# A change to a kernel

A Trainium2 kernel in raw Bass. Each change is traced through the code before it is run; then its result is given, and at the end why.

## The inputs

From the reference program:

~~~python
D_MODEL = 1024
BATCH = 1
SEQ = 512
DEPTH = 2
CHUNK = 64
Q_BLOCK = 128
RMS_EPS = 1e-6
ROPE_THETA = 500000.0
MLA_ROPE_THETA = 10000.0
MACARON_WEIGHT = 0.5
N_MOD = 9
D_FF = 2816
FOX_HEADS = 8
FOX_HD = 64
FOX_GATE_BIAS = 3.0
DSA_HEADS = 8
DSA_HD = 64
DSA_ROT = DSA_HD // 4
IDX_HEADS = 4
IDX_HD = 64
IDX_ROT = IDX_HD // 4
DSA_TOPK_MAX = 256
MLA_HEADS = 8
MLA_NOPE = 128
MLA_ROPE = 64
MLA_V = 128
MLA_Q_LORA = 384
MLA_KV_LORA = 256
MLA_DOWN = MLA_Q_LORA + MLA_KV_LORA + MLA_ROPE
HYB_SIZES = (FOX_HEADS * FOX_HD, FOX_HEADS * FOX_HD, FOX_HEADS * FOX_HD, FOX_HEADS,
             DSA_HEADS * DSA_HD, DSA_HEADS * DSA_HD, DSA_HEADS * DSA_HD,
             IDX_HEADS * IDX_HD, IDX_HEADS, IDX_HD)
HYB_IN = sum(HYB_SIZES)
HYB_OUT = FOX_HEADS * FOX_HD + DSA_HEADS * DSA_HD
N_EVEN = (DEPTH + 1) // 2
N_ODD = DEPTH // 2
D_FF_2 = 4 * D_MODEL
EPS = 1e-6
NEG_BIG = -1e30
M_HEADS = 4
M_DIM = D_MODEL // 16
M_WIDTH = M_HEADS * M_DIM
M_CONV = 4
M_CHUNK = 128
def setup_inputs(seed=0):
    out = dict(first_inputs(seed))
    for name, value in second_inputs(seed + 1).items():
        if name != "x":
            out[name + "_2"] = value
    return out
def setup_inputs(seed=0):
    import zlib
    import numpy as np
    out = dict(_drawn_inputs(seed))
    spreads = {}
    factors = {'norm_g': 5.083,
     'fox_b_f': 3.504,
     'mla_q_norm': 8.0,
     'mla_kv_norm': 8.0,
     'mlstm_norm_g_2': 8.0,
     'diff_q_norm_g_2': 7.515,
     'diff_k_norm_g_2': 7.57,
     'diff_subln_g_2': 4.37,
     'hgrn_lb_param_2': 3.283,
     'hgrn_norm_g_2': 8.0}
    for name, (base, spread) in spreads.items():
        noise = np.random.default_rng([zlib.crc32(name.encode()), seed]).standard_normal(out[name].shape)
        drawn = base * np.exp(spread * noise) if base else spread * noise
        out[name] = __import__('jax').numpy.asarray(drawn.astype(out[name].dtype))
    for name, factor in factors.items():
        out[name] = (out[name] * factor).astype(out[name].dtype)
    return out
~~~

## The kernel

This version passes the check below. Parts that the changes do not touch are left out, as marked.

~~~python
import math
from contextlib import ExitStack
import numpy as np
import concourse.bass as bass
from concourse import mybir
F32 = mybir.dt.float32
F32R = mybir.dt.float32r
I32 = mybir.dt.int32
U32 = mybir.dt.uint32
ALU = mybir.AluOpType
ACT = mybir.ActivationFunctionType
AX = mybir.AxisListType
P = 128
T = 512
NB = T // P
D = 1024
DC = D // P
# ... lines 18 to 21 left out
DEPTH = 2
# ... lines 23 to 31 left out
DIFF_H = 4
RING = 4
# ... lines 34 to 46 left out
COFF2, NCONST2 = _offsets(CONSTS2)
# ... lines 48 to 59 left out
        for ch, per in chains:
# ... lines 61 to 74 left out
        self.it, self.per, self.base = None, 0, 0
    def enter(self, per):
        self.base, self.per = self.n, per
# ... lines 78 to 80 left out
        self.it = None
# ... lines 82 to 85 left out
class Place:
# ... lines 87 to 91 left out
        self.norm = self.sq = self.silu = self.tu = self.ur = 0
        self.rope = self.unit = self.prob = self.head = 0
        self.seen = {}
    def got(self, name, n=1):
        self.seen[name] = self.seen.get(name, 0) + n
        self.eng.wait_ge(self.sems(name), self.seen[name])
    def passed(self, name, n=1):
        self.seen[name] = self.seen.get(name, 0) + n
    def groups_taken(self):
        if self.group:
            self.eng.wait_ge(self.sems("lin_taken0"), (self.group + 1) // 2)
        if self.group > 1:
            self.eng.wait_ge(self.sems("lin_taken1"), self.group // 2)
    def chunk_final(self, c, per):
        g = self.group - DC // per + c // per
        if self.group:
            self.eng.wait_ge(self.sems(f"lin_taken{g % 2}"), g // 2 + 1)
# ... lines 109 to 112 left out
XQ, XK, XO, AQ, AK, HQ, HF, HG, GI, GF, XV, AV, HV, SP = 0, 2, 4, 6, 10, 14, 16, 18, 20, 21, 22, 24, 28, 30
def build(nc, x, small, consts, consts2, pos, adab, w, out):
    with ExitStack() as ctx:
        sems = {}
        def s(name):
            if name not in sems:
                sems[name] = ctx.enter_context(nc.semaphore(name))
            return sems[name]
# ... lines 121 to 130 left out
        big = sb("big", [P, 32, T])
        wk = sb("wk", [P, 6, T])
        tabs = sb("tabs", [P, 4, T])
        ring = sb("ring", [P, RING, SLAB])
        S = sb("S", [P, 2, T])
        E = sb("E", [P, 4, T])
# ... lines 137 to 146 left out
        rt = sb("rt", [P, T])
        rstd = sb("rstd", [P, T])
        sq = sb("sq", [P, 2, T])
        st = sb("st", [P, 64])
# ... lines 151 to 159 left out
        posi = big[:, 24, :].bitcast(I32)
        sqa = wk[:, 3, :]
        tmpf = tmp[:, :, :].rearrange("p a b -> p (a b)")
        cst2 = ada_in[:, :, :].rearrange("p a b -> p (a b)")
# ... lines 164 to 175 stand in the diff
            return sm[:, SOFF[name][0] + a:SOFF[name][0] + a + n]
        def blk(b):
            return slice(b * P, (b + 1) * P)
# ... lines 179 to 185 left out
        xv, av, hv = vals(XV, 256), vals(AV, T), vals(HV, 256)
# ... lines 187 to 210 left out
        def _(sp):
# ... lines 212 to 215 left out
            def load_ada(a, it):
                if a >= 2:
                    sp.wait_ge(s("ada_summed"), at(a - 1, it, RING))
                src = w["ada"][a] if isinstance(it, int) else w["ada"][it * RING + a]
# ... lines 220 to 223 left out
            for name, n, width, _, _ in ORDER:
                n_ada = beside(pl, name)
                if name == consts2_at:
                    sp.wait_ge(s("ada_summed"), N_ADA)
                    sp.dma_start(cst2[:, 0:NCONST2], consts2).then_inc(s("const2_in"), 16)
                def load(k, it):
# ... lines 230 to 232 left out
                    src = w[name][k] if isinstance(it, int) else w[name][it * RING + k]
                    sp.dma_start(ring[:, slab % RING, 0:width], src).then_inc(s(f"w_in{slab % RING}"), 16)
# ... lines 235 to 244 left out
        def _(pe):
            pl = Place(pe, s)
            def mm(o, lhsT, rhs, start=True, stop=True):
                return pe.matmul(o, lhsT=lhsT, rhs=rhs, start=start, stop=stop)
            def ada_sum(a, it):
                pe.wait_ge(s("ada_summed"), at(a + 1, it, RING))
# ... lines 251 to 257 stand in the diff
                def products(o, c, n_c, a, b):
                    passes = ((a[0], b[0]), (a[0], b[1]), (a[1], b[0])) if cut else ((a, b),)
                    for i, (x_, y_) in enumerate(passes):
                        last = mm(o, x_, y_, start=c == 0 and i == 0, stop=c == n_c - 1 and i == len(passes) - 1)
                    return last
                def body(k, it):
# ... lines 264 to 273 left out
                    def weights(cols):
# ... lines 275 to 280 left out
                    elif kind == "fm":
                        for c in range(width // 256):
                            for f in range(2):
                                last = products(LP[p][:, f, :], c, width // 256,
                                                weights(slice(c * 256 + f * P, c * 256 + f * P + P)), src(c))
                    else:
                        for b in range(NB):
                            for c in range(width // 256):
# ... lines 289 to 294 stand in the diff
                pl.slab += n
                pl.group += n
                pl.ada += n_ada
                pl.cut += n if cut else 0
            def square_sum(n, weights):
                if pl.norm:
                    pe.wait_ge(s("rt_ready"), pl.norm)
                for c in range(n):
                    pe.wait_ge(s("sq_ready"), pl.sq + c + 1)
                    mm(XB[0][:, :], weights, sq[:, c % 2, :], start=c == 0, stop=c == n - 1)\
                        .then_inc(s("sq_used"), 1)
# ... lines 306 to 312 stand in the diff
                    pl.sq += 1
                    pl.norm += 1
            def total_sum():
                if pl.norm:
                    pe.wait_ge(s("rt_ready"), pl.norm)
                pl.got("squares_summed")
                mm(XB[0][:, :], cc("ones"), sqa).then_inc(s("total_ready"), 1)
                pl.norm += 1
            def norm(high):
# ... lines 322 to 324 left out
                used = set()
                def src(c):
# ... lines 327 to 331 left out
            def hidden_src(n, per=1):
                first, high, low = pl.low, big_r[:, 0:n, :], big_r[:, n:2 * n, :]
                pl.low += n // per
                used = set()
                def src(c):
                    if c // per not in used:
                        used.add(c // per)
                        pe.wait_ge(s("h_cut"), first + c // per + 1)
                    return high[:, c, :], low[:, c, :]
                return src
            def ffn(up, down):
                src = norm(u_hi1)
                linear(up + "a", "fm", src)
                linear(down + "a", "down", hidden_src(FC // 2))
                linear(up + "b", "fm", src)
# ... lines 347 to 354 stand in the diff
                pl.rope += len(chunks)
            def attention(heads, score, val, hd, maps=1):
                per = P // hd
# ... lines 358 to 362 left out
                for n in range(n_units + 3):
                    if n < n_units:
                        hh, qb = divmod(n, NB)
                        for m in range(maps):
# ... lines 367 to 369 left out
                            score(hh, m, qb, XB[k % 2]).then_inc(s("scores_done"), 1)
                    if 0 <= n - 2 < n_units:
# ... lines 372 to 376 left out
                        src = wk[:, 4 + k % 2, :] if maps == 2 else E[:, k % 4, :]
# ... lines 378 to 406 left out
            src = norm(u_hi1)
# ... lines 408 to 413 left out
            def fox_score(hh, _, qb, bank):
                W = (qb + 1) * P
# ... lines 416 to 448 left out
            def mla_score(hh, _, qb, bank):
                W = (qb + 1) * P
# ... lines 451 to 455 left out
            linear("mlao", "fm", lambda c: u[:, c, :])
            ffn("gu11", "dn11")
            pe.wait_ge(s("const2_in"), 16)
            total_sum()
# ... lines 460 to 474 stand in the diff
                last.then_inc(s("a_cols"), 1)
                pl.got("conv_silu", 4)
                u0 = l * 4 * NB
# ... lines 478 to 485 left out
                for n in range(4 * NB + 1):
                    hh, b = divmod(n, NB)
                    if n < 4 * NB:
                        if b == 0:
                            if l * 4 + hh:
                                pe.wait_ge(s("g_taken"), l * 4 + hh)
                            mm(XB[0][:, :], cc("ident")[0:4, hh:hh + 1].to_broadcast([4, P]),
                               gate_row(slice(0, 4), 5)).then_inc(s("g_ready"), 1)
                        if u0 + n >= 2:
                            pe.wait_ge(s("ms_ready"), u0 + n - 1)
                        mm(XB[1 + n % 2][:, 0:T - b * P], big[half(hh), XK + hh // 2, blk(b)],
                           big[half(hh), XQ + hh // 2, b * P:T]).then_inc(s("mqk_done"), 1)
                    if n:
                        weighted(n - 1)
                pl.got("em_rows")
# ... lines 501 to 507 stand in the diff
                    for step in range(10):
                        pl.got("z_ready")
                        for j in range(2):
# ... lines 511 to 542 left out
                src = norm(u_hi2)
# ... lines 544 to 547 left out
        def _(act):
            pl = Place(act, s)
            def f(o, i, fn, **kw):
                return act.activation(o, i, fn, **kw)
            def rms(srcs, size):
                for c, src in enumerate(srcs):
                    if pl.sq + c >= 2:
                        act.wait_ge(s("sq_used"), pl.sq + c - 1)
                    f(sq[:, c % 2, :], src, ACT.Square).then_inc(s("sq_ready"), 1)
                pl.sq += len(srcs)
                act.wait_ge(s("sq_used"), pl.sq)
                if pl.norm:
# ... lines 560 to 580 stand in the diff
                act.wait_ge(s(f"w_in{slot}"), at(16 * (slab // RING + 1), it, 16))
                if q >= 2:
                    act.wait_ge(s("lin_done"), at(CUT_SLABS[q - 2][0] + 1, it, RING))
                f(w_hi[:, q % 2, 0:width], ring[:, slot, 0:width], ACT.Copy).then_inc(s("w_high"), 1)
            def layer(name, take=None, last=False):
                n = WIDTH[name][0]
                def body(k, it):
                    if take:
                        take(k, it)
                    high(pl.cut + k + 2, it)
                slab_loop(act, n - 2, body)
                for k in (n - 2, n - 1):
                    if take:
                        take(k, 0)
                    if not last:
                        high(pl.cut + k + 2)
                pl.slab += n
                pl.group += n
                pl.cut += n
            def high_input(dst, shift=None):
                for c in range(DC + 1):
                    if c < DC:
                        act.wait_ge(s("u_scaled"), pl.tu + c + 1)
                        if shift is not None:
                            f(u[:, c, :], u[:, c, :], ACT.Identity, bias=mod[:, shift + c:shift + c + 1])\
                                .then_inc(s("u_shifted"), 1)
                    if c:
                        if shift is not None:
# ... lines 609 to 622 stand in the diff
                pl.passed("sq_added", DC - 1)
                pl.got("total_ready")
                if pl.norm:
                    act.wait_ge(s("rstd_ready"), pl.norm)
                f(rt[:, :], XB[0][:, :], ACT.Sqrt, scale=1.0 / D, bias=cc("eps")).then_inc(s("rt_ready"), 1)
                pl.norm += 1
# ... lines 629 to 632 left out
            def ffn(l, j, up, down, per=1):
                first = up == "gu00"
                cut_at = () if first else (4, 6) if per == 2 else (7,)
# ... lines 636 to 639 left out
                for part in "ab":
                    g0, s0 = pl.group, pl.slab
                    def silu(k, it):
                        act.wait_ge(s("lin_done"), at(s0 + k + 1, it, RING))
                        p = (g0 + k) % 2
# ... lines 645 to 654 stand in the diff
                u0, p0 = pl.unit, pl.prob
                for n in range(n_units + 2):
                    if n < n_units:
                        W = (n % NB + 1) * P
                        for m in range(maps):
                            k = u0 + n * maps + m
                            act.wait_ge(s("smax_done"), k + 1)
                            if maps == 2:
                                if p0 + n >= 2:
                                    act.wait_ge(s("probs_done"), p0 + n - 1)
                            elif p0 + n >= 4:
                                act.wait_ge(s("transposed"), p0 + n - 3)
                            e = (2 * (p0 + n) + m) % 4 if maps == 2 else (p0 + n) % 4
                            f(E[:, e, 0:W], S[:, k % 2, 0:W], ACT.Exp, scale=scale, bias=stat[:, k % 4, 0:1],
                              accum_out=stat[:, k % 4, 1:2]).then_inc(s("exp_done"), 1)
                    if n >= 2:
                        k = p0 + n - 2
                        W = ((n - 2) % NB + 1) * P
                        act.wait_ge(s("transposed"), k + 1)
                        if k >= 2:
                            act.wait_ge(s("pv_done"), k - 1)
                        f(ET[:, k % 2, 0:W], XB[2 + k % 2][:, 0:W], ACT.Copy).then_inc(s("pt_done"), 1)
                pl.unit += n_units * maps
# ... lines 678 to 683 stand in the diff
            high(pl.cut + 1)
            layer("hyb")
            layer("hybv", last=True)
            def log_sigmoid_parts(row):
                pl.got("gate_abs")
                r = slice(0, row)
                f(gate_row(r, 2), gate_row(r, 2), ACT.Exp, scale=-1.0).then_inc(s("scalar_chain"), 1)
                pl.got("scalar_chain")
                f(gate_row(r, 2), gate_row(r, 2), ACT.Ln, bias=1.0).then_inc(s("gate_ln"), 1)
            log_sigmoid_parts(8)
            for n in range(3 * IDX_H):
# ... lines 695 to 697 left out
                W = (n // IDX_H + 2) * P
                f(S[:, n % 2, 0:W], XB[n % 2][:, 0:W], ACT.Relu, scale=0.125).then_inc(s("idx_relu"), 1)
# ... lines 700 to 713 left out
            skip("mlav")
            attention(MLA_H, 192.0 ** -0.5, P)
            skip("mlao")
# ... lines 717 to 746 stand in the diff
                    bias = tokw[:, 4 * b + hh:4 * b + hh + 1]
                    last = f(E[:, n % 4, 0:P], wk[:, 2 + n % 2, 0:P], ACT.Exp, bias=bias)
                    if b < NB - 1:
                        last = f(E[:, n % 4, P:T - b * P], wk[:, hh % 2, (b + 1) * P:T], ACT.Exp, bias=bias)
# ... lines 751 to 754 left out
                for cp in range(2):
                    f(big[:, HQ + cp, :], big[:, HQ + cp, :], ACT.Silu)
                    f(big[:, HG + cp, :], big[:, HG + cp, :], ACT.Silu)
                    f(wk[:, 4, :], big[:, HF + cp, :], ACT.Sigmoid, scale=-1.0).then_inc(s("scalar_chain"), 1)
# ... lines 759 to 762 left out
                    for step in range(1, 10):
# ... lines 764 to 766 left out
                        f(S[:, step % 2, :], wk[:, step % 2, :], ACT.Exp).then_inc(s("ex_ready"), 1)
# ... lines 768 to 783 left out
        def _(gp):
# ... lines 785 to 790 left out
            def layer(name, take=None, last=False):
                n = WIDTH[name][0]
                def body(k, it):
                    if take:
                        take(k, it)
                    rest(pl.cut + k + 2, it)
                slab_loop(gp, n - 2, body)
                for k in (n - 2, n - 1):
                    if take:
                        take(k, 0)
                    if not last:
                        rest(pl.cut + k + 2)
                pl.group += n
                pl.cut += n
            def skip(*names):
                pl.group += sum(WIDTH[x_][0] for x_ in names)
            def low_hidden(n, per):
                g0, first = pl.group, pl.low
                pl.low += n // per
                def take(k, it):
                    p = (g0 + k) % 2
                    gp.wait_ge(s("h_high"), at(first + k + 1, it, RING))
                    a = k * per
                    hi, lo = (slice(c, c + per) if isinstance(it, int) else bass.ds(it * per * RING + c, per)
                              for c in (a, n + a))
                    src = tmp[:, p, (2 - per) * T:2 * T].rearrange("p (a b) -> p a b", a=per)
                    gp.tensor_tensor(big_r[:, lo, :], src, big_r[:, hi, :].bitcast(F32), ALU.subtract)\
                        .then_inc(s("h_cut"), 1)
# ... lines 819 to 845 left out
            def turn(chunks, t):
                for i, c in enumerate(chunks):
                    k = pl.rope + i
                    if k >= 2:
                        gp.wait_ge(s("rope_done"), k - 1)
                    gp.wait_ge(s("rot_done"), k + 1)
                    gp.tensor_tensor(S[:, k % 2, :], big[:, c, :], t, ALU.mult).then_inc(s("rope_cos"), 1)
                pl.rope += len(chunks)
# ... lines 854 to 898 left out
        def _(dve):
            pl = Place(dve, s)
            link = Chain(dve, s("vector_chain"))
            tt, ts, stt = dve.tensor_tensor, dve.tensor_scalar, dve.scalar_tensor_tensor
            def ada_acc_(a, it):
# ... lines 904 to 906 left out
                for c in range(1, DC):
                    ins = stt(ada_acc[:, :], wv[:, c * 256:(c + 1) * 256], csil[:, c:c + 1], ada_acc[:, :],
# ... lines 909 to 922 left out
            def take(name, body):
                n = WIDTH[name][0]
                n_ada = beside(pl, name)
                def one(k, it):
                    dve.wait_ge(s("lin_done"), at(pl.slab + k + 1, it, RING))
                    body(k, it, (pl.group + k) % 2)
                    if n_ada == n or k < n_ada:
                        ada_take(UP0 + pl.ada + k, it)
                        a = UP0 + 1 + pl.ada + k
                        if a < N_ADA or not isinstance(it, int):
                            ada_acc_(a, it)
                slab_loop(dve, n, one, chains=[(link, DC - 1)] if n_ada == n else (),
                          peel=4 if pl.slab == 0 else n_ada if 0 < n_ada < n else None)
                pl.slab += n
                pl.group += n
                pl.ada += n_ada
# ... lines 939 to 941 left out
            def root(i=0):
                dve.wait_ge(s("rt_ready"), pl.norm + 1)
                pl.norm += 1
                dve.reciprocal(rstds[i % 2], rts[i % 2]).then_inc(s("rstd_ready"), 1)
                dve.wait_ge(s("rstd_ready"), pl.norm)
            def scale_in(dst, gains):
                root()
                for c in range(DC):
                    stt(dst[:, c, :], h[:, c, :], gains[:, c:c + 1], rstd[:, :], ALU.mult, ALU.mult)\
                        .then_inc(s("u_scaled"), 1)
# ... lines 952 to 964 left out
            def cut_hidden(k, it, p, first, per, product):
# ... lines 966 to 970 left out
                ts(big_r[:, dyn(big, k, it, per, per), :], o, 1.0, None, ALU.mult).then_inc(s("h_high"), 1)
            def hidden(k, it, p):
# ... lines 973 to 986 stand in the diff
                    link(ts(wk[:, 1, :], wk[:, 0, :], cc(freq), None, ALU.mult))
                    link(ts(wk[:, 2, :], wk[:, 1, :], 1 / (2 * math.pi), 0.25 * quarter, ALU.mult, ALU.add))
                    link(ts(wk[:, 2, :], wk[:, 2, :], MAGIC, None, ALU.add))
                    link(ts(wk[:, 2, :], wk[:, 2, :], MAGIC, None, ALU.subtract))
                    link(stt(wk[:, 1, :], wk[:, 2, :], -C1, wk[:, 1, :], ALU.mult, ALU.add))
                    link(stt(wk[:, 1, :], wk[:, 2, :], -C2, wk[:, 1, :], ALU.mult, ALU.add))
                    link(stt(wk[:, 1, :], wk[:, 2, :], -C3, wk[:, 1, :], ALU.mult, ALU.add))
# ... lines 994 to 999 stand in the diff
                    ada_acc_(UP0, 0)
                def add(k, it, p):
                    at_ = dyn(h, k, it, 1, 1)
                    o, g = h[:, at_, :], gate[:, at_]
                    stt(o, LP[p][:, 0:1, :], g, o, ALU.mult, ALU.add).then_inc(s(f"lin_taken{p}"), 1)
                for part in "ab":
                    take(up + part, hidden)
                    pl.silu += FC // 2
# ... lines 1008 to 1015 stand in the diff
            def residual(l, j, name):
                mod_gate(l, j, 1.0)
                def add(k, it, p):
                    for i in range(2):
                        c = 2 * k + i
                        ins = stt(h[:, c, :], LP[p][:, i, :], gate[:, c:c + 1], h[:, c, :], ALU.mult, ALU.add)
                    ins.then_inc(s(f"lin_taken{p}"), 1)
# ... lines 1023 to 1029 left out
            def tokens(dsts):
                def body(k, it, p):
                    ts(dsts[k], LPF[p].rearrange("p (t c) -> p t c", c=256), 1.0, None, ALU.mult)\
                        .then_inc(s(f"lin_taken{p}"), 1)
                return body
            def turn(chunks, t):
                for i, c in enumerate(chunks):
                    k = pl.rope + i
                    dve.wait_ge(s("rot_done"), k + 1)
                    link(tt(wk[:, k % 2, :], t, XB[1 + k % 2][:, :], ALU.mult))
                    dve.wait_ge(s("rope_cos"), k + 1)
                    tt(big[:, c, :], wk[:, k % 2, :], S[:, k % 2, :], ALU.add).then_inc(s("rope_done"), 1)
                pl.rope += len(chunks)
                dve.wait_ge(s("rope_done"), pl.rope)
            def attention(heads, scale, hd, mask, dst, maps=1, lam=None, beside=None):
                per = P // hd
# ... lines 1046 to 1050 left out
                for n in range(n_units + 3):
                    if n < n_units:
                        qb = n % NB
                        W = (qb + 1) * P
# ... lines 1055 to 1064 left out
                    if 1 <= n <= n_units:
                        i = n - 1
                        W = (i % NB + 1) * P
# ... lines 1068 to 1090 left out
            def log_sigmoid(src, rows, bias):
                link(ts(gate_row(rows, 0), src, bias, None, ALU.add))
                link(ts(gate_row(rows, 1), gate_row(rows, 0), 0.0, None, ALU.min))
                stt(gate_row(rows, 2), gate_row(rows, 0), -1.0, gate_row(rows, 0), ALU.mult, ALU.max).then_inc(s("gate_abs"), 1)
                pl.got("gate_ln")
                link(tt(gate_row(rows, 0), gate_row(rows, 1), gate_row(rows, 2), ALU.subtract))
            dve.wait_ge(s("const_in"), 80)
# ... lines 1098 to 1103 stand in the diff
            take("hyb", plain(0))
            take("hybv", tokens([fv[:, :, 0:256], fv[:, :, 256:512], dv[:, :, 0:256], dv[:, :, 256:512]]))
            turn(list(range(DQ, DQ + 8)) + [IQ, IQ + 1, IK], tabs[:, 0, :])
# ... lines 1107 to 1111 left out
            ts(gate_row(r8, 0), gate_row(r8, 1), -8.0, None, ALU.mult).then_inc(s("cum_ready"), 1)
            pl.got("iw_raw")
            link(ts(tokw[:, :], XB[3][:, 0:16], 0.5, None, ALU.mult))
            def causal(qb, W):
# ... lines 1116 to 1120 left out
            for qb in range(1, NB):
                W, sc = (qb + 1) * P, scores(qb)
                for i in range(IDX_H):
# ... lines 1124 to 1126 left out
                    if i == 0:
                        ins = ts(sc, S[:, n % 2, 0:W], iwc, None, ALU.mult)
                    else:
                        ins = stt(sc, S[:, n % 2, 0:W], iwc, sc, ALU.mult, ALU.add)
# ... lines 1131 to 1133 left out
            def select(r):
# ... lines 1135 to 1137 left out
                src = work if i else sc
# ... lines 1139 to 1163 left out
            for c0, n, name in ((CQ, 3, "q_norm"), (CKV, 2, "kv_norm")):
                root()
                for c in range(n):
                    ins = stt(big[:, c0 + c, :], big[:, c0 + c, :], sp_(name, c), rstd[:, :], ALU.mult, ALU.mult)
                ins.then_inc(s("latent_ready"), 1)
                pl.got("latent_ready")
            take("mlaq", plain(QN))
            take("mlak", plain(KN))
            take("mlav", tokens(mv))
            turn([KR] + list(range(QR, QR + 4)), tabs[:, 2, :])
# ... lines 1174 to 1236 stand in the diff
                link(dve.tensor_tensor_scan(gate_row(r4, 4), ones_row(r4), gate_row(r4, 0), 0.0,
                                            ALU.mult, ALU.add))
# ... lines 1239 to 1248 stand in the diff
                for n in range(4 * NB + 1):
                    if n < 4 * NB:
                        hh, b = divmod(n, NB)
                        if b == 0:
                            pl.got("g_ready")
                            dve.tensor_copy(wk[:, hh % 2, :], XB[0][:, :]).then_inc(s("g_taken"), 1)
# ... lines 1255 to 1257 left out
                    if n:
                        i = n - 1
                        hh, b = divmod(i, NB)
                        W = T - b * P
# ... lines 1262 to 1268 left out
                for cp in range(2):
                    pl.got("em_ready")
                    dve.tensor_copy(wk[:, 2, :], XB[3][:, :]).then_inc(s("em_taken"), 1)
# ... lines 1272 to 1280 left out
                for cp in range(2):
# ... lines 1282 to 1301 left out
                    for step in range(10):
                        if 1 <= step < 9:
                            exponents(step + 1)
                        for j in range(2):
# ... lines 1306 to 1311 left out
                            if step == 0:
                                ins = tt(ad, m, bk, ALU.mult)
                            elif step < 8:
                                ins = dve.copy_predicated(ad, m.bitcast(U32), bk)
                            elif step == 8:
                                dve.tensor_copy(tmp[:, j, 0:P], bank[:, 0:P])
                                ins = dve.tensor_copy(tmp[:, j, 640:768], bank[:, P:2 * P])
                            else:
                                ins = dve.tensor_copy(tmp[:, j, P:640], bank[:, :])
# ... lines 1321 to 1346 left out
def _const_table(lam):
# ... lines 1348 to 1387 left out
    inv = np.float32(500000.0) ** (-np.arange(half, dtype=np.float32) / half)
# ... lines 1389 to 1396 left out
    for cp in range(2):
# ... lines 1398 to 1409 left out
def kernel(**inp):
# ... lines 1411 to 1434 left out
    W = {"ada": np.concatenate([_fm(a["ada_w"][l]) for l in range(DEPTH)])}
# ... lines 1436 to 1464 left out
        for i, part in enumerate("ab"):
# ... lines 1466 to 1479 left out
        return nc.dram_tensor(name, arr.shape, mybir.dt.from_np(arr.dtype), kind="ExternalInput").ap()
# ... lines 1481 to 1486 left out
    got = r.results[0]["out"]
    return np.ascontiguousarray(got.transpose(1, 0, 2).reshape(D, T).T)[None]
~~~

## The check

Each version is built for the chip and then run in the instruction-level simulator with its race detector on. The run must end, and the outputs must be finite and agree with the reference within bounds. A version can fail by a data race, a semaphore race, a deadlock, NaN or inf, wrong values, a read of memory that it has not written, or a refusal by the build. The simulator fills memory that was never written with NaN and refuses most reads of bytes that still belong to an earlier tile.

## Change 1, to the kernel above

~~~diff
--- before.py
+++ after.py
@@ -164,12 +164,12 @@
         LP = [ctx.enter_context(nc.psum_tensor(f"LP{i}", [P, 2, T], F32)) for i in range(2)]
         XB = [ctx.enter_context(nc.psum_tensor(f"XB{i}", [P, T], F32)) for i in range(4)]
         LPF = [t[:, :, :].rearrange("p a b -> p (a b)") for t in LP]
-        rts, rstds = [rt[:, :], wk[:, 4, :]], [rstd[:, :], wk[:, 5, :]]
+        rts, rstds = [rt[:, :], cst2[:, NCONST2:NCONST2 + T]], [rstd[:, :], cst2[:, NCONST2 + T:NCONST2 + 2 * T]]
         def cc(name, a=0, n=None):
             t, (o, wd) = (cst, COFF[name]) if name in COFF else (cst2, COFF2[name])
             return t[:, o + a:o + (wd if n is None else a + n)]
         def gate_row(rows, i):
-            return tmpf[rows, i * T:(i + 1) * T] if i < 4 else tabs[rows, i - 4, :]
+            return tmpf[rows, i * T:(i + 1) * T] if i < 4 else tabs[rows, i - 2, :]
         def ones_row(rows, n=T):
             return cc("ones", 0, 1)[rows, :].to_broadcast([rows.stop - rows.start, n])
         def sp_(name, a=0, n=1):
@@ -251,7 +251,7 @@
                 for f in range(2):
                     last = mm(XB[3][:, f:f + 1], ada_acc[:, f * P:(f + 1) * P], cc("ones", 0, 1))
                 last.then_inc(s("ada_col"), 1)
-            def linear(name, kind, src):
+            def linear(name, kind, src, after=None):
                 n, width, _ = WIDTH[name]
                 n_ada = beside(pl, name)
                 cut = name in CUT
@@ -289,6 +289,8 @@
                                 last = products(LPF[p][:, b * 256:(b + 1) * 256], c, width // 256,
                                                 tokens_of(c, b), weights(slice(c * 256, (c + 1) * 256)))
                     last.then_inc(s("lin_done"), 1)
+                    if after:
+                        after(k)
                     if n_ada == n or k < n_ada:
                         ada_sum(UP0 + pl.ada + k, it)
                 slab_loop(pe, n, body, peel=4 if pl.slab == 0 else n_ada if 0 < n_ada < n else None)
@@ -306,7 +308,7 @@
                 pl.sq += n
                 pl.norm += 1
             def square_sums(n, weights):
-                for i in range(n):
+                for i in range(n) if isinstance(n, int) else n:
                     pe.wait_ge(s("rt_ready"), pl.norm - (i > 0))
                     pe.wait_ge(s("sq_ready"), pl.sq + 1)
                     mm(XB[i % 2][:, :], weights, sq[:, i % 2, :]).then_inc(s("sq_used"), 1)
@@ -347,8 +349,10 @@
                 if up == "gu10":
                     ada_sum(N_ADA - 1, 0)
                 linear(down + "b", "down", hidden_src(FC // 2))
-            def rotate(chunks, weights):
+            def rotate(chunks, weights, ready=None):
                 for i, c in enumerate(chunks):
+                    if ready:
+                        pl.got(ready)
                     if pl.rope + i >= 2:
                         pe.wait_ge(s("rope_done"), pl.rope + i - 1)
                     mm(XB[1 + (pl.rope + i) % 2][:, :], weights, big[:, c, :]).then_inc(s("rot_done"), 1)
@@ -460,15 +464,16 @@
             for l in range(DEPTH):
                 src = norm(u_hi2)
                 linear(f"in{l}", "fm", src)
-                linear(f"inv{l}", "tm", src)
-                square_sums(8, cc("blk64"))
-                pl.got("qk_normed", 8)
-                rotate(range(AQ, AQ + 8), cc("rot16"))
+                linear(f"inv{l}", "tm", src,
+                       after=lambda k: square_sums(range(2 * k, 2 * k + 2), cc("blk64")))
+                pe.wait_ge(s("rt_ready"), pl.norm)
+                rotate(range(AQ, AQ + 8), cc("rot16"), "qk_normed")
                 def diff_score(hh, m, qb, bank):
                     return mm(bank[:, 0:(qb + 1) * P], big[half(m), AQ + hh, blk(qb)],
                               big[half(m), AK + hh, 0:(qb + 1) * P])
                 attention(DIFF_H, diff_score, lambda hh, b: av[:, b, blk(hh)], P, maps=2)
                 square_sums(DIFF_H, cc("ones"))
+                pe.wait_ge(s("rt_ready"), pl.norm)
                 pl.got("gates_rows")
                 for b in range(NB):
                     last = mm(XB[3][:, 4 * b:4 * b + 4], gate_row(slice(0, 4), 3)[:, blk(b)], cc("ident")[0:4, 0:4])
@@ -501,7 +506,7 @@
                 for cp in range(2):
                     if cp:
                         pl.got("em_taken")
-                    mm(XB[3][:, :], cc("sel4", cp * P, P)[0:4, :], gate_row(slice(0, 4), 6)).then_inc(s("em_ready"), 1)
+                    mm(XB[3][:, :], cc("sel4", cp * P, P)[0:4, :], gate_row(slice(0, 4), 1)).then_inc(s("em_ready"), 1)
                     square_sum(1, cc("blk64"))
                 pl.got("em_taken")
                 for cp in range(2):
@@ -560,21 +565,24 @@
                     act.wait_ge(s("rstd_ready"), pl.norm)
                 f(rt[:, :], XB[0][:, :], ACT.Sqrt, scale=1.0 / size, bias=cc("eps")).then_inc(s("rt_ready"), 1)
                 pl.norm += 1
+            def square_one(i, src):
+                if pl.sq >= 2:
+                    act.wait_ge(s("sq_used"), pl.sq - 1)
+                f(sq[:, i % 2, :], src, ACT.Square).then_inc(s("sq_ready"), 1)
+                pl.sq += 1
+            def root_one(i, used, size):
+                act.wait_ge(s("sq_used"), used)
+                act.wait_ge(s("rstd_ready"), pl.norm - (i > 0))
+                f(rts[i % 2], XB[i % 2][:, :], ACT.Sqrt, scale=1.0 / size, bias=cc("eps"))\
+                    .then_inc(s("rt_ready"), 1)
+                pl.norm += 1
             def rms_each(srcs, size):
-                n = len(srcs)
+                n, sq0 = len(srcs), pl.sq
                 for i in range(n + 1):
                     if i < n:
-                        if pl.sq + i >= 2:
-                            act.wait_ge(s("sq_used"), pl.sq + i - 1)
-                        f(sq[:, i % 2, :], srcs[i], ACT.Square).then_inc(s("sq_ready"), 1)
+                        square_one(i, srcs[i])
                     if i:
-                        j = i - 1
-                        act.wait_ge(s("sq_used"), pl.sq + j + 1)
-                        act.wait_ge(s("rstd_ready"), pl.norm - (j > 0))
-                        f(rts[j % 2], XB[j % 2][:, :], ACT.Sqrt, scale=1.0 / size, bias=cc("eps"))\
-                            .then_inc(s("rt_ready"), 1)
-                        pl.norm += 1
-                pl.sq += n
+                        root_one(i - 1, sq0 + i, size)
             def high(q, it=0):
                 slab, width = CUT_SLABS[q]
                 slot = slab % RING
@@ -609,14 +617,17 @@
                             pl.got("u_shifted")
                         f(dst[:, c - 1, :], u[:, c - 1, :], ACT.Copy).then_inc(s("u_high"), 1)
                 pl.tu += DC
-            def hrms(per=1, cut_at=(7,)):
+            def hrms(per=1, cut_at=(7,), normed=False):
                 if pl.norm:
                     act.wait_ge(s("total_ready"), pl.seen.get("total_ready", 0))
                 for c in range(DC):
                     for j, chunk in enumerate(cut_at):
                         if chunk == c:
                             high(pl.cut + j)
-                    pl.chunk_final(c, per)
+                    if normed:
+                        act.wait_ge(s("u_scaled"), pl.tu - DC + c + 1)
+                    else:
+                        pl.chunk_final(c, per)
                     if c >= 3:
                         act.wait_ge(s("sq_added"), pl.seen.get("sq_added", 0) + c - 2)
                     f(sq[:, c % 2, :] if c else sqa, h[:, c, :], ACT.Square).then_inc(s("h_squared"), 1)
@@ -645,10 +656,11 @@
                         f(tmp[:, p, 0:T], LP[p][:, 0, :], ACT.Silu).then_inc(s("silu_done"), 1)
                     layer(up + part, silu)
                     pl.low += FC // 2
-                    if up + part == "gu00b":
-                        for i in range(4):
-                            pl.got("ang_ready")
-                            f(tabs[:, i, :], wk[:, 4 + i % 2, :], ACT.Sin).then_inc(s("tab_ready"), 1)
+                    if up + part == "gu11a":
+                        pl.got("lb_shifted")
+                        f(st[:, 22:26], st[:, 18:22], ACT.Exp).then_inc(s("lb_exp"), 1)
+                        pl.got("lam_dots")
+                        f(st[:, 46:50], st[:, 42:46], ACT.Exp).then_inc(s("lam_exp"), 1)
                     layer(down + part, last=part == "b")
             def attention(heads, scale, hd, maps=1):
                 n_units = heads * NB
@@ -678,6 +690,9 @@
                 pl.prob += n_units
             act.wait_ge(s("const_in"), 80)
             f(csil[:, :], sp_("cond", 0, DC), ACT.Silu).then_inc(s("cond_ready"), 1)
+            for i in range(4):
+                pl.got("ang_ready")
+                f(tabs[:, i, :], wk[:, 4 + i % 2, :], ACT.Sin).then_inc(s("tab_ready"), 1)
             ffn(0, 0, "gu00", "dn00")
             hrms()
             high_input(u_hi1, (3 * 1) * DC)
@@ -717,30 +732,38 @@
             ffn(1, 2, "gu11", "dn11", 2)
             hrms()
             pl.tu += DC
-            act.wait_ge(s("u_scaled"), 7 * DC)
-            pl.got("lb_shifted")
-            f(st[:, 22:26], st[:, 18:22], ACT.Exp).then_inc(s("lb_exp"), 1)
-            pl.got("lam_dots")
-            f(st[:, 46:50], st[:, 42:46], ACT.Exp).then_inc(s("lam_exp"), 1)
             for l in range(DEPTH):
-                hrms(cut_at=(7,) if l else ())
+                if l:
+                    hrms()
+                else:
+                    hrms(cut_at=(), normed=True)
                 high_input(u_hi2)
                 high(pl.cut + 1)
                 layer(f"in{l}")
-                layer(f"inv{l}", last=True)
+                log_sigmoid_parts(4)
                 pl.groups_taken()
-                rms_each([big[:, AQ + c, :] for c in range(8)], 64)
+                sq0 = pl.sq
+                for i in range(2):
+                    square_one(i, big[:, AQ + i, :])
+                def roots_and_conv(k):
+                    for i in (2 * k, 2 * k + 1):
+                        root_one(i, sq0 + i + 1, 64)
+                    pl.got("conv_raw")
+                    f(big[:, XQ + k, :], big[:, SP + k % 2, :], ACT.Silu).then_inc(s("conv_silu"), 1)
+                def beside_values(k, it):
+                    if k:
+                        roots_and_conv(k - 1)
+                        for i in (2 * k, 2 * k + 1):
+                            square_one(i, big[:, AQ + i, :])
+                layer(f"inv{l}", beside_values, last=True)
+                roots_and_conv(3)
                 attention(DIFF_H, 0.125, P, maps=2)
                 act.wait_ge(s("o_taken"), 4 + 4 + 8 + 4 * (l + 1))
                 rms_each([u[:, 2 + c, :] for c in range(DIFF_H)], P)
-                for c in range(4):
-                    pl.got("conv_raw")
-                    f(big[:, XQ + c, :], wk[:, c % 2, :], ACT.Silu).then_inc(s("conv_silu"), 1)
                 for c in range(2):
                     f(big[:, XO + c, :], big[:, XO + c, :], ACT.Sigmoid).then_inc(s("o_sigmoid"), 1)
-                log_sigmoid_parts(4)
                 pl.got("em_log")
-                f(gate_row(slice(0, 4), 6), gate_row(slice(0, 4), 6), ACT.Exp, scale=-1.0).then_inc(s("em_rows"), 1)
+                f(gate_row(slice(0, 4), 1), gate_row(slice(0, 4), 1), ACT.Exp, scale=-1.0).then_inc(s("em_rows"), 1)
                 for n in range(4 * NB):
                     hh, b = divmod(n, NB)
                     pl.got("g_diag")
@@ -973,14 +996,15 @@
                 dve.wait_ge(s("silu_done"), at(pl.silu + k + 1, it, RING))
                 cut_hidden(k, it, p, pl.low, 1, lambda o:
                            tt(o, tmp[:, p, 0:T].unsqueeze(1), LP[p][:, 1:2, :], ALU.mult))
-            def position_tables():
+            def position_table(i):
                 C1 = 6.28125
                 C2 = float(np.float32(2 * math.pi - C1).view(np.int32) & ~0xfff and
                            (np.array(2 * math.pi - C1, np.float32).view(np.int32) & np.int32(~0xfff)).view(np.float32))
                 C3 = 2 * math.pi - C1 - C2
                 MAGIC = 1.5 * 2 ** 23
-                link(dve.tensor_copy(wk[:, 0, :], posi))
-                for i, (freq, quarter) in enumerate((("invf16", 0), ("invf16", 1), ("invf64", 0), ("invf64", 1))):
+                if i == 0:
+                    link(dve.tensor_copy(wk[:, 0, :], posi))
+                for freq, quarter in ((("invf16", 0), ("invf16", 1), ("invf64", 0), ("invf64", 1))[i],):
                     o = 4 + i % 2
                     if i >= 2:
                         dve.wait_ge(s("tab_ready"), i - 1)
@@ -994,6 +1018,34 @@
                     link(ts(wk[:, 1, :], wk[:, 1, :], math.pi / 2 * quarter, -3.1415925, ALU.add, ALU.max))
                     ts(wk[:, o, :], wk[:, 1, :], 3.1415925, None, ALU.min).then_inc(s("ang_ready"), 1)
                     dve.wait_ge(s("ang_ready"), i + 1)
+            def second_block_constants():
+                dve.wait_ge(s("const2_in"), 16)
+                lb = sp_("lb", 0, 4)
+                link(tt(st[:, 16:18], lb[:, 0:2], lb[:, 2:4], ALU.max))
+                for l in range(DEPTH):
+                    ins = tt(st[:, 18 + 2 * l:20 + 2 * l], lb[:, 2 * l:2 * l + 2], st[:, 16:18], ALU.subtract)
+                ins.then_inc(s("lb_shifted"), 1)
+                pl.got("lb_exp")
+                link(tt(st[:, 26:28], st[:, 22:24], st[:, 24:26], ALU.add))
+                link(dve.reciprocal(st[:, 28:30], st[:, 26:28]))
+                for l in range(DEPTH):
+                    link(tt(st[:, 30 + 2 * l:32 + 2 * l], st[:, 22 + 2 * l:24 + 2 * l], st[:, 28:30], ALU.mult))
+                link(tt(st[:, 34:36], st[:, 30:32], st[:, 30:32], ALU.subtract))
+                link(tt(st[:, 36:38], st[:, 30:32], st[:, 32:34], ALU.add))
+                link(tt(st[:, 36:38], st[:, 36:38], st[:, 30:32], ALU.subtract))
+                link(ts(st[:, 38:42], st[:, 34:38], -1.0, 1.0, ALU.mult, ALU.add))
+                for l in range(DEPTH):
+                    for i in range(2):
+                        a = l * 256 + 128 * i
+                        link(dve.tensor_tensor_reduce(
+                            out=rt[:, 0:64], in0=cc("lam", a, 64), in1=cc("lam", a + 64, 64), scale=1.0,
+                            scalar=0.0, op0=ALU.mult, op1=ALU.add, accum_out=st[:, 42 + 2 * l + i:43 + 2 * l + i]))
+                dve.nop().then_inc(s("lam_dots"), 1)
+                pl.got("lam_exp")
+                for l in range(DEPTH):
+                    init = 0.8 - 0.6 * math.exp(-0.3 * l)
+                    link(tt(st[:, 50 + l:51 + l], st[:, 47 + 2 * l:48 + 2 * l], st[:, 46 + 2 * l:47 + 2 * l], ALU.subtract))
+                    link(ts(st[:, 50 + l:51 + l], st[:, 50 + l:51 + l], -init, None, ALU.add))
             def ffn(l, j, up, down):
                 mod_in(l, j)
                 if up == "gu00":
@@ -1008,8 +1060,8 @@
                     pl.low += FC // 2
                     if up + part == "gu10b":
                         ada_take(N_ADA - 1, 0)
-                    if up + part == "gu00b":
-                        position_tables()
+                    if up + part == "gu11a":
+                        second_block_constants()
                     if part == "a":
                         mod_gate(l, j, 0.5)
                     take(down + part, add)
@@ -1098,6 +1150,8 @@
             dve.wait_ge(s("cond_ready"), 1)
             for a in range(UP0):
                 ada_take(a, 0)
+                if a < 4:
+                    position_table(a)
             ffn(0, 0, "gu00", "dn00")
             pl.got("tab_ready", 4)
             mod_in(0, 1)
@@ -1174,63 +1228,13 @@
             attention(MLA_H, 192.0 ** -0.5, P, chunked, 0)
             residual(1, 1, "mlao")
             ffn(1, 2, "gu11", "dn11")
-            dve.wait_ge(s("const2_in"), 16)
             scale_in(h, sp_("final_g", 0, DC))
             dve.wait_ge(s("u_scaled"), pl.tu)
-            lb = sp_("lb", 0, 4)
-            link(tt(st[:, 16:18], lb[:, 0:2], lb[:, 2:4], ALU.max))
-            for l in range(DEPTH):
-                ins = tt(st[:, 18 + 2 * l:20 + 2 * l], lb[:, 2 * l:2 * l + 2], st[:, 16:18], ALU.subtract)
-            ins.then_inc(s("lb_shifted"), 1)
-            pl.got("lb_exp")
-            link(tt(st[:, 26:28], st[:, 22:24], st[:, 24:26], ALU.add))
-            link(dve.reciprocal(st[:, 28:30], st[:, 26:28]))
-            for l in range(DEPTH):
-                link(tt(st[:, 30 + 2 * l:32 + 2 * l], st[:, 22 + 2 * l:24 + 2 * l], st[:, 28:30], ALU.mult))
-            link(tt(st[:, 34:36], st[:, 30:32], st[:, 30:32], ALU.subtract))
-            link(tt(st[:, 36:38], st[:, 30:32], st[:, 32:34], ALU.add))
-            link(tt(st[:, 36:38], st[:, 36:38], st[:, 30:32], ALU.subtract))
-            link(ts(st[:, 38:42], st[:, 34:38], -1.0, 1.0, ALU.mult, ALU.add))
-            for l in range(DEPTH):
-                for i in range(2):
-                    a = l * 256 + 128 * i
-                    link(dve.tensor_tensor_reduce(
-                        out=wk[:, 0, 0:64], in0=cc("lam", a, 64), in1=cc("lam", a + 64, 64), scale=1.0,
-                        scalar=0.0, op0=ALU.mult, op1=ALU.add, accum_out=st[:, 42 + 2 * l + i:43 + 2 * l + i]))
-            dve.nop().then_inc(s("lam_dots"), 1)
-            pl.got("lam_exp")
-            for l in range(DEPTH):
-                init = 0.8 - 0.6 * math.exp(-0.3 * l)
-                link(tt(st[:, 50 + l:51 + l], st[:, 47 + 2 * l:48 + 2 * l], st[:, 46 + 2 * l:47 + 2 * l], ALU.subtract))
-                link(ts(st[:, 50 + l:51 + l], st[:, 50 + l:51 + l], -init, None, ALU.add))
             for l in range(DEPTH):
                 init = 0.8 - 0.6 * math.exp(-0.3 * l)
                 scale_in(u, sp_("norm1", l * DC, DC))
                 take(f"in{l}", plain(0))
-                take(f"inv{l}", tokens([xv[:, :, :], av[:, :, 0:256], av[:, :, 256:512], hv[:, :, :]]))
-                for i in range(8):
-                    root(i)
-                    stt(big[:, AQ + i, :], big[:, AQ + i, :], sp_("qn" if i < 4 else "kn", l), rstds[i % 2],
-                        ALU.mult, ALU.mult).then_inc(s("qk_normed"), 1)
-                    pl.got("qk_normed")
-                turn(range(AQ, AQ + 8), cc("diff_sin"))
-                attention(DIFF_H, 0.125, P, causal, 2, maps=2, lam=st[:, 50 + l:51 + l])
-                link(ts(st[:, 52:53], sp_("subln", l), 1.0 - init, None, ALU.mult))
-                for c in range(DIFF_H):
-                    root(c)
-                    link(stt(u[:, 2 + c, :], u[:, 2 + c, :], st[:, 52:53], rstds[c % 2], ALU.mult, ALU.mult))
-                for c in range(4):
-                    if c >= 2:
-                        pl.got("conv_silu")
-                    y, xx = wk[:, c % 2, :], big[:, XQ + c, :]
-                    tap = [sp_("conv", (l * 4 + c) * 4 + i) for i in range(4)]
-                    link(ts(y, xx, tap[3], None, ALU.mult))
-                    for d in (1, 2, 3):
-                        ins = stt(y[:, d:T], xx[:, 0:T - d], tap[3 - d], y[:, d:T], ALU.mult, ALU.add)
-                        if d < 3:
-                            link(ins)
-                    ins.then_inc(s("conv_raw"), 1)
-                pl.got("conv_silu", 2)
+                pl.groups_taken()
                 r4 = slice(0, 4)
                 log_sigmoid(big[0:4, GF, :], r4, sp_("gateb", 2 * l + 1)[0:4, :])
                 link(ts(gate_row(r4, 1), big[0:4, GI, :], sp_("gateb", 2 * l)[0:4, :], None, ALU.add))
@@ -1239,10 +1243,42 @@
                 link(tt(gate_row(r4, 3), gate_row(r4, 1), gate_row(r4, 4), ALU.subtract))
                 link(dve.tensor_tensor_scan(gate_row(r4, 2), gate_row(r4, 3), gate_row(r4, 3), 0.0,
                                             ALU.max, ALU.max))
-                link(tt(gate_row(r4, 6), gate_row(r4, 2), gate_row(r4, 4), ALU.add))
+                link(tt(gate_row(r4, 1), gate_row(r4, 2), gate_row(r4, 4), ALU.add))
                 dve.nop().then_inc(s("em_log"), 1)
                 link(ts(gate_row(r4, 5), gate_row(r4, 2), -1.0, None, ALU.mult))
                 dve.nop().then_inc(s("gates_rows"), 1)
+                def conv(c):
+                    if c >= 2:
+                        pl.got("conv_silu")
+                    y, xx = big[:, SP + c % 2, :], big[:, XQ + c, :]
+                    tap = [sp_("conv", (l * 4 + c) * 4 + i) for i in range(4)]
+                    link(ts(y, xx, tap[3], None, ALU.mult))
+                    for d in (1, 2, 3):
+                        ins = stt(y[:, d:T], xx[:, 0:T - d], tap[3 - d], y[:, d:T], ALU.mult, ALU.add)
+                        if d < 3:
+                            link(ins)
+                    ins.then_inc(s("conv_raw"), 1)
+                def norm_qk(i):
+                    root(i)
+                    stt(big[:, AQ + i, :], big[:, AQ + i, :], sp_("qn" if i < 4 else "kn", l), rstds[i % 2],
+                        ALU.mult, ALU.mult).then_inc(s("qk_normed"), 1)
+                    pl.got("qk_normed")
+                values = tokens([xv[:, :, :], av[:, :, 0:256], av[:, :, 256:512], hv[:, :, :]])
+                def values_and_others(k, it, p):
+                    values(k, it, p)
+                    conv(k)
+                    for i in range(2 * k - 2, 2 * k) if k else ():
+                        norm_qk(i)
+                take(f"inv{l}", values_and_others)
+                norm_qk(6)
+                norm_qk(7)
+                turn(range(AQ, AQ + 8), cc("diff_sin"))
+                attention(DIFF_H, 0.125, P, causal, 2, maps=2, lam=st[:, 50 + l:51 + l])
+                link(ts(st[:, 52:53], sp_("subln", l), 1.0 - init, None, ALU.mult))
+                for c in range(DIFF_H):
+                    root(c)
+                    link(stt(u[:, 2 + c, :], u[:, 2 + c, :], st[:, 52:53], rstds[c % 2], ALU.mult, ALU.mult))
+                pl.got("conv_silu", 2)
                 pl.got("a_cols")
                 link(dve.tensor_copy(tokw[:, :], XB[3][:, 0:16]))
                 u0 = l * 4 * NB
~~~

### Trace

Step 1, hunks in order.
- `rts`/`rstds`: the second slot moves from `wk[:, 4/5, :]` to `cst2` at `NCONST2`.
- `gate_row`: rows 4 and 5 move to `tabs` 2 and 3. Row 6 gives way to row 1 in `tmpf`.
- `linear` gains `after(k)`, `square_sums` takes a range, and `rotate` gains a per-chunk wait.
- PE, second block: q/k square sums run beside `inv{l}`, and two `rt_ready` waits are added.
- ACT: `square_one`, `root_one` and `hrms(normed)` appear. The `lb`/`lam` exponentials move behind `gu11a`, the Sin tables move to the start, and roots and convolution run beside `inv{l}`.
- DVE: `position_table(i)` goes into the opening loop, and `second_block_constants` goes behind `gu11a`. Gates come before `inv{l}`. `conv` writes `big[:, SP + c % 2, :]`.

Step 2, the slot in `cst2`. Does it collide with the constants or with ada slabs? The columns begin at `NCONST2`, past `cst2[:, 0:NCONST2]`. SP loads the constants only after `sp.wait_ge(s("ada_summed"), N_ADA)`, so the ada slabs are consumed by then. The printed uses of index 1 are `rms_each`, `root_one` and `root(i)` in the second block; the first block's printed calls are `root()`, slot 0. The width of `ada_in` is left out, so the room for 1024 more columns cannot be formed.

Step 3, gate rows. After the change the highest index is 5, giving `tabs[rows, 3, :]`, which is inside four. MLA's printed `turn` reads `tabs[:, 2, :]`, long before. Row 1 is `tmp[0, 512:1024]`. HGRN writes `tmp[:, j, 640:768]` and other parts late, after DVE's `pl.got("em_ready")` for both `cp`, and those increments complete after PE's read of row 1. Rows 1, 3 and 5 must now survive the attention. The printed attention lines use `S`, `E`, `ET`, `wk`, `stat` and `XB`; part of the DVE body is left out.

Step 4, the Sin tables. Could the opening deadlock? DVE waits `cond_ready`, then takes ada slab 0 and builds table 0. Table 2 waits `tab_ready` 1. ACT, after `csil`, gets `ang_ready` 1 and writes table 0, so that wait is met. Table 3 waits 2, likewise met. DVE needs PE's `ada_summed`, and PE's opening loop waits on ACT only for `cond_ready`. `a < 4` needs `UP0` of at least 4, and its value is left out; the first `mod_in` needs shift and scale, 2048 columns at 256 per slab, which suggests at least 8. `posi` is `big` chunk 24, and DVE waits `const_in` 80 first; which loads that counts is left out.

Step 5, `second_block_constants`. DVE finishes `take("gu11a")`, waits `const2_in`, and increments `lb_shifted`. ACT has ended `layer("gu11a")`, whose last `high` calls need only loads and `lin_done`, then gets `lb_shifted` and increments `lb_exp`. The `lam` pair runs the same way, so neither waits on something behind it. The scratch `rt[:, 0:64]` was last read by DVE's reciprocal, and `root` waits `rstd_ready`. ACT's next write of `rt` follows its own `lam_dots` wait. The place of `consts2_at` is left out. A place later than `dn11a` would hang, since DVE would stop taking groups; its ada guard is satisfied once `gu10b` ends.

Step 6, `hrms(normed=True)`. The removed wait was `u_scaled >= 7 * DC`. With `pl.tu` at 7·DC, chunk 0 waits 6·DC+1 and chunk 7 waits 7·DC. `scale_in(h, ...)` increments once per chunk in order, so each square reads a final chunk.

Step 7, the interleaved `inv{l}`, with norm count N and square count Q at entry. ACT squares 0 and 1 after `pl.groups_taken()`. PE slab 0, then `after(0)`: i=0 waits `rt_ready` N; i=1 waits (N+1)−1 = N. ACT k=0 issues `high(cut+2)`, which needs `lin_done` of slab 0; this is incremented before `after`. DVE k=0 takes values and runs `conv(0)`.

ACT k=1: root 0 waits Q+1 and `rstd_ready` N; root 1 waits Q+2 and N. It then gets `conv_raw` 1, already given, squares 2 and 3 (`sq_used` Q+1, Q+2), and issues `high(cut+3)`, which needs slab 1. PE slab 1 needs `w_high` from the previous layer's tail, so it is done. `after(1)` waits `rt_ready` N+1 and N+2, both given.

DVE k=1: values, `conv(1)`, norms 0 and 1. ACT k=2: root 2 waits `rstd_ready` N+1, root 3 N+2, both given; `conv_raw` 2 is given. DVE k=2: slab 2's weights came at ACT k=0; `conv(2)` waits `conv_silu` 1, given at ACT k=1.

Last trip: `conv(3)` waits `conv_silu` 2, given at ACT k=2, and slab 3's weights came at ACT k=1. `roots_and_conv(3)` waits `rstd_ready` N+5 and N+6 and `conv_raw` 4, all from DVE k=3. No cycle appears.

Step 8, is `k` a Python number there? ACT's loop has n−2 = 2 trips, and `tokens` already indexes `dsts[k]` for four slabs. That agrees with an unrolled loop.

Step 9, memory in that stretch. In-place `big[:, AQ + i, :]`: DVE's write waits `rt_ready`, which follows `sq_used`, which follows the Square. `rt` is rewritten for i=2 only after `rstd_ready` N+1, the first reciprocal's completion. `SP` is 30, so chunks 30 and 31 of 32; `conv(2)` overwrites 30 after `conv_silu` 1. ACT writes `XQ + k` after `conv_raw`, the last read by DVE. Other users of `SP` are not printed.

Step 10, PSUM. `rotate` writes `XB[1]` and `XB[2]`; the new `pe.wait_ge(s("rt_ready"), pl.norm)` orders it behind ACT's roots on `XB[1]`. `gates_rows` now fires early, so it no longer proves the later roots done; the second added wait replaces that before `XB[0]` and `XB[1]` are reused. `XB[3]` was read by ACT into `ET`, with `pt_done` counted per unit; the PE wait on it is left out.

Step 11, the gates. DVE's own `pl.groups_taken()` precedes the read of `big[0:4, GF, :]`. ACT's `log_sigmoid_parts(4)` follows `layer("in")` and needs only `gate_abs`. `em_log` and `gates_rows` ride on nops behind `link`, which the chain makes completion waits. The Trainium skill's PSUM page says a nop alone is no completion signal, so the `link` is what closes this. ACT's final Exp on row 1 waits `em_log`, and PE's read waits `em_rows`.

Step 12, weighing. No printed line gives a certain fault. The open places are the room in `ada_in`, the place of `consts2_at`, and unprinted users of `tmp`, `tabs` 2–3 and `SP` during attention. The riskiest new access is the rotation's write of `XB[1]` behind the overlapped roots, and `pe.wait_ge(s("rt_ready"), pl.norm)` closes it. The forecast is a pass.

Verdict before the run: it passes the check (chance of passing: 75 in 100).

### Result

The version passed the check.

## Why change 1 passed

A near version failed with a data race:

~~~text
PsumBankConflict: PSUM bank conflict (core 0): Activation READ(XB0) and the earlier PE WRITE(XB0) both use PSUM bank 4, partitions 0-31, and nothing orders them: the earlier instruction is PE instruction #9606 and engine Activation is only synchronized with PE instructions through #9600.
Prior Instruction I-10157 :  PE Matmult wait:S[conv_silu]>=4 out=[dt.float32@XB0_set:[[512, 128], [1, 512]]] in=[dt.float32@tabs_53_set+1536:[[2048, 4], [1, 512]], dt.float32@cst_60_set:[[1923, 4], [0, 128]]] start_tensor_calc=True stop_tensor_calc=True tile_size=(32, 128) tile_position=(0, 0)  update:S[g_ready]++1
[cut]
~~~

From that version to this one:

~~~diff
--- before.py
+++ after.py
@@ -474,4 +474,5 @@
                 attention(DIFF_H, diff_score, lambda hh, b: av[:, b, blk(hh)], P, maps=2)
                 square_sums(DIFF_H, cc("ones"))
+                pe.wait_ge(s("rt_ready"), pl.norm)
                 pl.got("gates_rows")
                 for b in range(NB):
~~~

The place that could most easily break is PE's first reuse of `XB[0]` after the attention's `square_sums(DIFF_H, cc("ones"))`. That call waits at most for the root two places back: with M norms before it, i=2 waits M+1 and i=3 waits M+2. Roots 2 and 3, which ACT reads from `XB[0]` and `XB[1]`, are then still open.

Before the change two waits covered them. `gates_rows` came from DVE after its four `root(c)` calls, and `conv_silu` came from ACT after `rms_each`. The change moves both producers ahead of the attention, so PE finds both counts already met. The added `pe.wait_ge(s("rt_ready"), pl.norm)` restores the order, because `rt_ready` is incremented by the Sqrt that reads the bank.

The near version differs by that line alone. Its message names the `g_ready` matmul writing XB0 (`wait:S[conv_silu]>=4`, so the first of the two layers) and an ACT read of XB0 that knows PE only through #9600, not #9606. The message does not print the reader; it is likely root 2. The rule, that nothing may leave two engines' uses of one bank and quadrant unordered, is in the message and in the Trainium skill's page on PSUM, which says the chip raises an error rather than arbitrating.

The trace in hindsight. The forecast was right. Step 10 decided it: `gates_rows` "no longer proves the later roots done; the second added wait replaces that". It leaves out that `conv_silu` gave the same cover and also moved early. Step 12 ranked the rotation's wait on `XB[1]` as riskiest; the near version shows the later wait, which step 10 had named, to be needed. What happens without the rotation's wait is not run.

Steps 2, 3, 4, 5, 9 and 10 left doubts on unprinted lines: the width of `ada_in`, users of `tmp` and `tabs` during the attention, `UP0` and the loads behind `const_in`, the place of `consts2_at`, other users of `SP`, and the `pt_done` wait. Step 8 inferred an unrolled loop. The pass settles these for the simulator only.

To carry over. When a change moves the producer of a semaphore earlier, list what each wait on it also proved by its old position, here that ACT had finished reading a PSUM bank, and check that another wait now stands before the bank's next write.
